# A change to a kernel

A Trainium2 kernel in Tile for eight cores. Each change is traced through the code before it is run; then its result is given, and at the end why.

## The inputs

From the reference program:

~~~python
D_MODEL = 1024
BATCH = 1
SEQ = 512
DEPTH = 2
N_MIXERS = 2
EXPAND = 2
D_INNER = EXPAND * D_MODEL
HEAD_SIZE = 64
N_HEADS = D_INNER // HEAD_SIZE
LORA_DECAY = 64
LORA_A = 64
LORA_V = 32
N_LERP = 6
CONV_WIDTH = 3
N_RWKV = (DEPTH + 1) // 2
N_CONV = DEPTH // 2
RMS_EPS = 1e-6
GN_EPS = 64e-5
L2_EPS = 1e-12
DEPTH_2 = 1
CHUNK = 64
CONV_DIM = D_MODEL // 2
CONV_WIDTH_2 = 31
N_HEADS_2 = 8
HEAD_DIM = 64
ATT_DIM = N_HEADS_2 * HEAD_DIM
QBLOCK = 128
D_FF = ((8 * D_MODEL + 3 * 256 - 1) // (3 * 256)) * 256
EPS = 1e-6
IN_COLS = 2 * CONV_DIM + 3 * ATT_DIM + 2 * D_MODEL
_drawn_inputs = setup_float32
def setup_float32(seed=0):
    out = dict(first_inputs(seed))
    for name, value in second_inputs(seed + 1).items():
        if name != "x":
            out[name + "_2"] = value
    return out
def setup_float32(seed=0):
    import zlib
    import numpy as np
    out = dict(_drawn_inputs(seed))
    spreads = {}
    factors = {'a_w1': 3.381,
     'a_w2': 3.38,
     'a_lnw': 3.843,
     'a_lnb': 3.817,
     'conv_ln_b_2': 5.103,
     'b_conv_branch_2': 2.964,
     'b_norm': 3.903}
    for name, (base, spread) in spreads.items():
        noise = np.random.default_rng([zlib.crc32(name.encode()), seed]).standard_normal(out[name].shape)
        drawn = base * np.exp(spread * noise) if base else spread * noise
        out[name] = __import__('jax').numpy.asarray(drawn.astype(out[name].dtype))
    for name, factor in factors.items():
        out[name] = (out[name] * factor).astype(out[name].dtype)
    return out
def setup_inputs():
    return {k: jnp.asarray(v).astype(jnp.bfloat16) for k, v in setup_float32(0).items()}
~~~

## The kernel

This version passes the check below. Parts that the changes do not touch are left out, as marked.

~~~python
import math
from concourse import mybir, bass
from concourse.kernels.custom_comms.mesh import (
    tile_mesh_allgather_device as _ag,
    tile_mesh_alltoall_device as _a2a,
)
BF = mybir.dt.bfloat16
F = mybir.dt.float32
H = mybir.dt.float16
U16 = mybir.dt.uint16
A = mybir.AluOpType
AF = mybir.ActivationFunctionType
G = [list(range(8))]
# ... lines 14 to 26 left out
def bc(ap, n):
    return ap.unsqueeze(len(ap.shape)).broadcast_to(list(ap.shape) + [n])
def bm(ap, n):
    return ap.unsqueeze(1).broadcast_to([ap.shape[0], n] + list(ap.shape[1:]))
def kernel(tc, ins, outs):
    nc = tc.nc
    V, S, P, T = nc.vector, nc.scalar, nc.gpsimd, nc.tensor
    dbg = globals().get("DBG")
    out = outs[0]
    pid_sp = nc.sync.partition_id()
    import contextlib
    es = contextlib.ExitStack()
    with es:
        per = es.enter_context(tc.sbuf_pool(name="per", bufs=1))
# ... lines 41 to 46 stand in the diff
        onesc = per.tile([128, 128], H, name="onesc")
        bones = per.tile([128, 128], H, name="bones")
        P.memset(ones_b[:], 1.0)
        P.memset(ident[:], 0.0)
        P.affine_select(out=ident[:], in_=ident[:], compare_op=A.not_equal, fill=1.0, base=0,
                        pattern=[[-1, 128]], channel_multiplier=1)
        V.tensor_copy(idh[:], ident[:])
        P.memset(bones[:], 0.0)
        P.memset(bones[0:64, 0:64], 1.0)
        P.memset(bones[64:128, 64:128], 1.0)
        P.memset(onesc[:], 0.0)
        P.memset(onesc[0:64, :], 1.0 / 512)
        idst = per.tile([128, 64], BF, name="idst")
        V.tensor_tensor(idst[:], ident[:, 0:64], ident[:, 64:128], A.add)
        eps6 = per.tile([128, 1], F, name="eps6")
        P.memset(eps6[:], 1e-6)
        epsgn = per.tile([128, 1], F, name="epsgn")
        P.memset(epsgn[:], 64e-5)
        lnb17 = per.tile([128, 1], F, name="lnb17")
        P.memset(lnb17[:], 0.5 * 17 * math.log(2.0))
        v1 = per.tile([128, 128], BF, name="v1")
        v1e = per.tile([64, 128], BF, name="v1e")
        v2 = per.tile([35, 128], BF, name="v2")
# ... lines 70 to 72 left out
        win2 = per.tile([128, 8, 1024], BF, name="win2", tag="w16")
        with blk1:
            wa = blk1.enter_context(tc.sbuf_pool(name="wa", bufs=1))
            b1 = blk1.enter_context(tc.sbuf_pool(name="b1", bufs=1))
            xt = wa.tile([128, 4, 1024], BF, name="xt", tag="xt")
            xv = ins["x"][0].rearrange("(n p) d -> n p d", p=128)
# ... lines 79 to 84 left out
            rows(v1e, 0, ins["a_mu"][0].rearrange("j (n p) -> (j n) p", p=128), 48)
            rows(v1e, 48, r128(ins["a_norm"][0]), 8)
            rows(v1e, 56, r128(ins["a_w0"][0]), 2)
            rows(v1e, 58, r128(ins["a_a0"][0]), 2)
            rows(v1e, 60, r128(ins["a_kk"][0]), 2)
            rows(v1e, 62, r128(ins["a_ka"][0]), 2)
            w1c = wa.tile([128, 8, 128], BF, name="w1c", tag="w1c")
            nc.sync.dma_start(out=w1c[:, :, 0:64], in_=ins["a_w1"][0].rearrange("(k p) f -> p k f", p=128))
            nc.sync.dma_start(out=w1c[:, :, 64:128], in_=ins["a_a1"][0].rearrange("(k p) f -> p k f", p=128))
            w2c = wa.tile([128, 256], BF, name="w2c")
            nc.sync.dma_start(out=w2c[0:64, :], in_=ins["a_w2"][0])
            nc.sync.dma_start(out=w2c[64:128, :], in_=ins["a_a2"][0])
            win = wa.tile([128, 4, 8, 256], BF, name="win", tag="win")
            for j in (1, 0, 2, 3):
                nc.sync.dma_start(out=win[:, j, :, :], in_=ins["a_w_in"][0, j].rearrange("(k p) f -> p k f", p=128))
# ... lines 100 to 102 left out
            rows(v1, 56, r128(ins["b_norm"][0]), 8, q_)
            rows(v1, 64, r128(ins["final_norm"]), 8, q_)
            rows(v1, 72, r128(ins["norm_mix_pre_2"]), 8, q_)
            rows(v1, 80, r128(ins["norm_mix_post_2"]), 8, q_)
            rows(v1, 88, r128(ins["norm_ffn_pre_2"]), 8, q_)
            rows(v1, 96, r128(ins["norm_ffn_post_2"]), 8, q_)
            rows(v1, 104, r128(ins["b_conv_branch_2"]), 8, q_)
            rows(v1, 120, r128(ins["a_lnb"][0]), 2, q_)
            rows(v1, 122, ins["b_conv"][0].rearrange("j (n p) -> (j n) p", p=128), 6, q_)
            nc.sync.dma_start(out=v2[0:15, :], in_=ins["conv_dw_w_2"][0:30, :].rearrange("(n two) c -> n (two c)", two=2))
            nc.sync.dma_start(out=v2[15:16, 0:64], in_=ins["conv_dw_w_2"][30:31, :])
            nc.sync.dma_start(out=v2[16:17, 0:64], in_=ins["conv_dw_b_2"].rearrange("(n p) -> n p", p=64))
            nc.sync.dma_start(out=v2[17:25, 0:64], in_=ins["conv_ln_g_2"].rearrange("(n p) -> n p", p=64))
            nc.sync.dma_start(out=v2[25:33, 0:64], in_=ins["conv_ln_b_2"].rearrange("(n p) -> n p", p=64))
            nc.sync.dma_start(out=v2[33:35, :], in_=ins["a_rk"][0].rearrange("(n two) c -> n (two c)", two=2))
            rows(v1, 112, r128(ins["a_lnw"][0]), 2, q_)
            nc.sync.dma_start(out=x1sb[:], in_=ins["x"][0].rearrange("(n p) d -> p n d", p=128)[:, :, bass.ds(pid_sp * 128, 128)])
            wout1 = per.tile([128, 16, 128], BF, name="wout1")
            nc.sync.dma_start(out=wout1[:], in_=ins["a_w_out"][0].rearrange("(k p) f -> p k f", p=128))
            bw = ins["b_w_in"][0].rearrange("(k p) (j n) -> p k j n", p=128, j=4)
            for j in (2, 0, 3, 1):
                nc.sync.dma_start(out=win2[:, :, 256 * j:256 * j + 256], in_=bw[:, :, j, bass.ds(pid_sp * 256, 256)])
            wout2 = per.tile([128, 16, 128], BF, name="wout2")
            nc.sync.dma_start(out=wout2[:], in_=ins["b_w_out"][0].rearrange("(k p) f -> p k f", p=128))
            w3 = per.tile([128, 8, 576], BF, name="w3", tag="w3")
            w3s = ins["w_in_2"].rearrange("(k p) n -> p k n", p=128)
            c0 = 0
            for base, n in ((0, 64), (512, 64), (1024, 64), (1536, 64), (2048, 64), (2560, 128), (3584, 128)):
                nc.sync.dma_start(out=w3[:, :, c0:c0 + n], in_=w3s[:, :, bass.ds(pid_sp * n + base, n)])
                c0 += n
            wd = ins["w_ffn_down_2"].rearrange("(r q) n -> q r n", q=352)
            wdn0 = per.tile([128, 8, 1024], BF, name="wdn0")
            nc.sync.dma_start(out=wdn0[:], in_=wd[0:128])
# ... lines 136 to 145 left out
            one1 = per.tile([128, 1], F, name="one1")
            P.memset(one1[:], 1.0)
            dml = per.tile([128, 1], F, name="dml")
            def table(f):
                S.activation(dml[:], one1[:], f)
            table(AF.Abs_reciprocal_sqrt)
            vec = per.tile([128, 128], F, name="vec")
            vece = per.tile([128, 64], F, name="vece")
            vec2 = per.tile([128, 35], F, name="vec2")
            xTo = per.tile([128, 512], BF, name="xTo")
            vb = bank(BF, "vb")
            T.transpose(vb[:, 0:64], v1e[:], ident[0:64, 0:64])
# ... lines 158 to 161 left out
            P.tensor_tensor(w1s[:, :, 0:64], w1c[:, :, 0:64], bc(vmu[:, 8:16], 64), A.mult)
            P.tensor_tensor(w1s[:, :, 64:128], w1c[:, :, 64:128], bc(vmu[:, 32:40], 64), A.mult)
# ... lines 164 to 166 left out
            def scale_w(j, eng):
                ws[j] = wa.tile([128, 8, 256], H, name=f"ws{j}", tag=wtag[j])
                if eng is P:
                    P.tensor_tensor(ws[j][:], win[:, j, :, :], bc(vmu[:, 8 * mui[j]:8 * mui[j] + 8], 256), A.mult)
                    return
                for dt in range(8):
                    c = mui[j] * 8 + dt
                    eng.tensor_scalar(ws[j][:, dt, :], win[:, j, dt, :], vece[:, c:c + 1], None, A.mult)
# ... lines 175 to 262 left out
            tha = ct("tha", tag="tha")
# ... lines 264 to 290 left out
            for q in range(2):
# ... lines 292 to 297 left out
                V.tensor_tensor(Lc[:, i4, 1:129], L3[:, i4, :], bc(Lm[:, i4], 128), A.subtract)
                S.activation(PP[:, i4, :], Lc[:, i4, :], AF.Exp)
                S.activation(PI[:, i4, :], Lc[:, i4, 1:129], AF.Exp, scale=-1.0)
                V.tensor_scalar(kr[:, sl], kC[:, sl], vece[:, 60 + q:61 + q], None, A.mult)
                V.tensor_tensor(sq[:, sl], kr[:, sl], kr[:, sl], A.mult)
                V.tensor_scalar(na[:, sl], tha[:, sl], -0.5, -0.5, A.mult, A.add)
                V.tensor_scalar(ff[:, sl], tha[:, sl], hka[:, q:q + 1], hka[:, 2 + q:3 + q], A.mult, A.add)
# ... lines 305 to 308 left out
            for q in range(2):
                nb = bank(F, "nb")
                nbs.append(nb)
# ... lines 312 to 315 left out
            for q in range(2):
                V.tensor_scalar(rn[:, 512 * q:512 * q + 512], nbs[q][:], 1e-24, None, A.max)
                S.activation(rn[:, 512 * q:512 * q + 512], rn[:, 512 * q:512 * q + 512], AF.Abs_reciprocal_sqrt)
            for q in range(2):
# ... lines 320 to 324 left out
                S.copy(rC[:, sl], pr[q][:])
                V.tensor_tensor(AR[:, i4, 128:256], c3(rC, q), PP[:, i4, 1:129], A.mult)
                V.tensor_tensor(kt[:, i4, :], c3(kp, q), PI[:, i4, :], A.mult)
            rk = ct("rk", tag="tha")
            table(AF.Silu)
# ... lines 330 to 333 left out
            AK = wa.tile([128, 16, 256], H, name="AK", tag="xt")
            stg = ct("stg", 1024, F, "f4b")
            def score(src, dst, h, cp, dve):
# ... lines 337 to 343 left out
                else:
                    st_ = stg[:, 512 * (cp % 2):512 * (cp % 2) + 512]
                    S.copy(st_, sb[:])
# ... lines 347 to 349 left out
            for g in range(2):
                for h in (2 * g, 2 * g + 1):
# ... lines 352 to 355 left out
                    V.copy_predicated(NN[:, 4 * h:4 * h + 4, :], u16(bm(mN[:], 4)), nb[:].rearrange("p (c t) -> p c t", t=128))
# ... lines 357 to 359 left out
            for q in range(2):
                i4 = slice(4 * q, 4 * q + 4)
                P.tensor_tensor(btp[:, i4, :], bt[:, i4, :], bc(PC[:, i4], 128), A.mult)
                P.tensor_tensor(ktp[:, i4, :], kt[:, i4, :], bc(PC[:, i4], 128), A.mult)
            vT = b1.tile([128, 4, 256], H, name="vT")
            for n in range(4):
                pb = bank(F, "pv")
                for dt in range(8):
                    T.matmul(pb[:, 0:256], hT[:, dt, 2 + 128 * n:130 + 128 * n], win[:, 2, dt, :], start=dt == 0, stop=False)
                for dt in range(8):
                    T.matmul(pb[:, 0:256], xx[:, dt, 128 * n:128 * n + 128], ws[2][:, dt, :], start=False, stop=dt == 7)
                S.copy(vT[:, n, :], pb[:, 0:256])
            XR = b1.tile([128, 16, 128], BF, name="XR", tag="f4c")
            tmB = b1.tile([128, 4, 256], H, name="tmB", tag="tw1")
            tmK = wa.tile([128, 4, 256], H, name="tmK", tag="w1c")
            gs = b1.tile([128, 2, 512], H, name="gs", tag="j2")
            gsl = b1.tile([128, 2, 512], H, name="gsl", tag="j1")
            addT = b1.tile([128, 2, 512], H, name="addT", tag="tkk")
# ... lines 378 to 381 left out
            def fill_tm(c):
                tb = bank(H, "tmb")
                for q in range(2):
                    i = q * 4 + c
                    T.transpose(tb[:, 256 + 128 * q:384 + 128 * q], btp[:, i, :], idh[:])
                    T.transpose(tb[:, 512 + 128 * q:640 + 128 * q], ktp[:, i, :], idh[:])
                S.copy(tmB[:, c, :], tb[:, 256:512])
                S.copy(tmK[:, c, :], tb[:, 512:768])
            def fill_xr(c):
                ta = bank(BF, "tma")
                for q in range(2):
                    T.transpose(ta[:, 128 * q:128 * q + 128], AR[:, q * 4 + c, 0:128], ident[:])
                S.copy(XR[:].rearrange("p (h c) x -> p h c x", c=4)[:, :, c, 0:64],
                       ta[:, 0:256].rearrange("p (h k) -> p h k", k=64))
            def fill_g(q, part):
                if part == 0:
                    gbk[q] = bank(F, "pg")
                for dt in range(4 * (part % 2), 4 * (part % 2) + 4):
                    if part < 2:
                        T.matmul(gbk[q][:], win[:, 3, dt, 128 * q:128 * q + 128], hm(dt), start=dt == 0, stop=False)
                    else:
                        T.matmul(gbk[q][:], ws[3][:, dt, 128 * q:128 * q + 128], xx[:, dt, :], start=False, stop=dt == 7)
                if part == 3:
                    S.activation(gs[:, q, :], gbk[q][:], AF.Silu)
            def fill_late():
                vb = bank(BF, "vb")
                T.transpose(vb[:, 0:128], v1[:], ident[:])
                T.transpose(vb[:, 128:163], v2[:], ident[0:35, 0:35])
                for n in range(4):
                    T.transpose(vb[:, 256 + n * 128:384 + n * 128], x1sb[:, n, :], ident[:])
                S.copy(vec[:], vb[:, 0:128])
                S.copy(vec2[:], vb[:, 128:163])
                S.copy(xTo[:], vb[:, 256:768])
                P.memset(rsel[:], 0.0)
                for q in range(2):
                    P.tensor_tensor(rk[:, 512 * q:512 * q + 512], rC[:, 512 * q:512 * q + 512], kp[:, 512 * q:512 * q + 512], A.mult)
                    for h in range(2):
                        P.tensor_copy(rsel[64 * h:64 * h + 64, 2 * q + h:2 * q + h + 1], vec2[64 * h:64 * h + 64, 33 + q:34 + q])
            def fill_bon():
# ... lines 421 to 424 left out
                                 rsel[:, 2 * q:2 * q + 2], start=True, stop=True)
                S.copy(sbn[:], sbb[:, 0:16])
                P.tensor_tensor(bon[:], vT[:].rearrange("p c (h v) -> p (c h) v", v=64), bc(sbn[:], 64), A.mult)
            def fill_addT():
                tb = bank(H, "btb")
                bon3 = bon[:].rearrange("p (c h) v -> p c (h v)", c=4)
                for q in range(2):
                    for c in range(4):
# ... lines 433 to 439 stand in the diff
                    sy = 8 * g + s
# ... lines 441 to 447 stand in the diff
            def fold_gains():
# ... lines 449 to 458 stand in the diff
            fills = [f for pr_ in zip(fills, gf + [lambda: None]) for f in pr_]
            fills += [lambda c=c: fill_tm(c) for c in range(4)] + [fill_bon]
            fills += [lambda c=c: fill_xr(c) for c in range(4)] + [lambda g=g: fill_av(g) for g in range(2)] + [fill_addT]
            fills = fills[::-1]
            def fill(n):
                for _ in range(n):
                    if fills:
                        fills.pop()()
# ... lines 467 to 469 left out
            for li, b in enumerate(lv):
                last = b == 64
# ... lines 472 to 482 left out
                for s0 in GS:
                    if not last:
# ... lines 485 to 491 left out
                for s0 in GS:
                    zb = bank(F, "zb")
                    T.matmul(zb[:], idh[:], half_cols(TT, s0, 8, b, 1), start=True, stop=False, skip_group_check=True)
                    for s in range(8):
                        T.matmul(zb[:, 64 * s:64 * s + 64], Td[:, s0 + s, :],
                                 half_cols(Yt, s0 + s, 1, b, 1), start=False, stop=s == 7, skip_group_check=True)
                    if not last:
                        zpb = bank(F, "zpb")
                        T.matmul(zpb[:], idh[:], half_cols(Td, s0, 8, b, 0), start=True, stop=False, skip_group_check=True)
                        for s in range(8):
                            T.matmul(zpb[:, 64 * s:64 * s + 64], Yt[:, s0 + s, :],
                                     half_cols(Td, s0 + s, 1, b, 0), start=False, stop=s == 7, skip_group_check=True)
                    S.copy(half_cols(TT, s0, 8, b, 1), m3(zb[:]))
                    if not last:
                        (V.tensor_copy if s0 else S.copy)(half_cols(Td, s0, 8, b, 0), m3(zpb[:]))
                    fill(2)
            fill(100)
            table(AF.Abs_reciprocal_sqrt)
# ... lines 510 to 513 left out
            DD = b1.tile([128, 8, 64], H, name="DD", tag="tnk")
            P.memset(MM[:], 0.0)
            P.memset(BB[:], 0.0)
            P.tensor_tensor(DD[:], bm(idst[:], 8), bc(PC, 64), A.mult)
            fold_gains()
            for h in range(4):
# ... lines 520 to 522 left out
                (S.copy if h % 2 else V.tensor_copy)(WX[:, 4 * h:4 * h + 4, :], wb_[:].rearrange("p (c x) -> p c x", x=128))
            mb = bank(F, "mb")
            for q in range(2):
                gb = bank(F, "gb")
                for c in range(4):
                    for hp in range(2):
# ... lines 529 to 531 left out
                        T.matmul(gb[pp, 128 * c:128 * c + 128], W_, AB[:, 4 * h + c, 128:256], start=True, stop=True)
# ... lines 533 to 538 left out
                for hp in range(2):
                    pp = slice(64 * hp, 64 * hp + 64)
                    S.copy(BB[pp, 4 * q:4 * q + 4, 64 * hp:64 * hp + 64],
                           bb[pp, :].rearrange("p (c k) -> p c k", k=128)[:, :, 64 * hp:64 * hp + 64])
                    V.tensor_tensor(MM[pp, 4 * q:4 * q + 4, 64 * hp:64 * hp + 64], mb[pp, 256 * q:256 * q + 256].rearrange("p (i k) -> p i k", k=64),
                                    DD[pp, 4 * q:4 * q + 4, :], A.add)
                V.tensor_tensor(GG[:, 4 * q:4 * q + 4, :], gb[:].rearrange("p (c t) -> p c t", t=128), AR[:, 4 * q:4 * q + 4, 128:256], A.add)
# ... lines 546 to 551 left out
            for c in range(4):
                yb = bank(F, "yob")
                ybk.append(yb)
                for h in range(4):
                    o = yb[:, 64 * h:64 * h + 64]
                    T.matmul(o, AK[:, 4 * h + c, 128:256], vT[:, c, 64 * h:64 * h + 64], start=h == 0, stop=False, skip_group_check=True)
                    T.matmul(o, AB[:, 4 * h + c, 128:256], WX[:, 4 * h + c, 64:128], start=False, stop=c == 0, skip_group_check=True)
            def chain(c):
                sb = bank(F, "stb")
                for q in range(2):
                    T.matmul(sb[:, 128 * q:128 * q + 128], ident[:], BB[:, 4 * q + c, :], start=True, stop=c == 0)
# ... lines 563 to 566 left out
            for c in range(4):
                yb = ybk[c]
                if c > 0:
                    for q in range(2):
                        T.matmul(yb[:, 128 * q:128 * q + 128], GG[:, 4 * q + c, :], Sst[:, c, q, :], start=False, stop=True, skip_group_check=True)
                if c < 3:
                    chain(c)
                S.copy(yv[:, c, :], yb[:, 0:256])
                S.activation(y2[:, c, :], yb[:, 0:256], AF.Square)
                V.tensor_reduce(s1[:, 4 * c:4 * c + 4], yv[:, c, :].rearrange("p (h v) -> p h v", v=64), mybir.AxisListType.X, A.add)
                V.tensor_reduce(s2[:, 4 * c:4 * c + 4], y2[:, c, :].rearrange("p (h v) -> p h v", v=64), mybir.AxisListType.X, A.add)
# ... lines 578 to 581 left out
            V.scalar_tensor_tensor(var[:], s2[:], 1.0 / 64, var[:], A.mult, A.subtract)
            V.tensor_scalar(var[:], var[:], 0.0, None, A.max)
            S.activation(var[:], var[:], AF.Abs_reciprocal_sqrt, bias=epsgn[:])
            nmr = b1.tile([128, 16], F, name="nmr")
            V.scalar_tensor_tensor(nmr[:], mean[:], -1.0, var[:], A.mult, A.mult)
            yn = b1.tile([128, 4, 256], H, name="yn", tag="tkC")
            for i in (0, 1, 4, 5, 8, 9, 12, 13, 2, 3, 6, 7, 10, 11, 14, 15):
                c, h = i // 4, i % 4
                sl = slice(64 * h, 64 * h + 64)
                if i % 2:
# ... lines 592 to 607 stand in the diff
                for dt in range(8):
                    for i, (w_, r_) in enumerate(parts):
                        T.matmul(b_[:, 64 * dt:64 * dt + 64], w_[:, 128 * dt:128 * dt + 128], r_, start=i == 0, stop=i == n - 1)
                return b_
            def k3(b_):
                return b_[:].rearrange("p (k t) -> p k t", t=64)
            def rstd(pool, src, name, scale=1.0 / 1024):
                q_ = pool.tile([128, 8, 64], BF, name=name + "q", tag="rq")
                S.activation(q_[:], src, AF.Square)
                b_ = bank(F, name + "b")
                for dt in range(8):
                    T.matmul(b_[:, 0:64], ones_b[:], q_[:, dt, :], start=dt == 0, stop=dt == 7)
                r_ = pool.tile([128, 64], F, name=name + "r", tag="rr")
                S.activation(r_[:], b_[:, 0:64], AF.Abs_reciprocal_sqrt, bias=eps6[:], scale=scale)
                return r_
# ... lines 623 to 630 stand in the diff
        l2 = es.enter_context(tc.sbuf_pool(name="l2", bufs=2))
        def norm_to(pool, src, r_, gofs, name, dtype=H):
            g_ = pool.tile([128, 8, 64], F, name=name + "g", tag="rg")
            V.tensor_tensor(g_[:], src, bc(vec[:, gofs:gofs + 8], 64), A.mult)
            h_ = pool.tile([128, 8, 64], dtype, name=name, tag="hh" if dtype == H else name)
            V.tensor_tensor(h_[:], g_[:], bm(r_[:], 8), A.mult)
            return h_
        def stats(src, ws_, name):
            q_ = lt.tile([128, 8, 512], BF, name=name + "q", tag="wd2")
            bs = [bank(F, name + f"b{i}") for i in range(len(ws_))]
            for dt in range(8):
                if dt % 2:
                    V.tensor_tensor(q_[:, dt, :], src[:, dt, :], src[:, dt, :], A.mult)
                else:
                    S.activation(q_[:, dt, :], src[:, dt, :], AF.Square)
            for i, b_ in enumerate(bs):
                for dt in range(8):
                    T.matmul(b_[:], ws_[i](dt), q_[:, dt, :], start=dt == 0, stop=dt == 7)
            return bs
        def projT(w_, hTT, c0, m, name):
            b_ = bank(F, name)
            for dt in range(8):
                T.matmul(b_[0:m, :], w_[:, dt, c0:c0 + m], hTT[:, :, dt, :], start=dt == 0, stop=dt == 7)
            return b_
        def projX(w_, hTT, c0, m, name):
            b_ = bank(F, name)
            for dt in range(8):
# ... lines 658 to 663 stand in the diff
        rA = lt.tile([128, 512], F, name="rA", tag="rA")
        rA2 = lt.tile([128, 512], F, name="rA2", tag="rA2")
        S.activation(rA[:], sA[:], AF.Abs_reciprocal_sqrt, bias=eps6[:], scale=1.0 / 1024)
# ... lines 667 to 675 stand in the diff
            snd2 = l2.tile([128, 512], BF, name=f"snd2{m}", tag="snd2")
            ub = ub0 if m == 0 else projX(win2, xAT, 512 + 128, 128, "ub")
            cb = projX(win2, xAT, 128 * m, 128, "cb")
            uS = lt.tile([128, 512], F, name=f"uS{m}", tag="uS")
            V.tensor_tensor(uS[:], ub[:], rA2[:], A.mult)
            cu = l2.tile([128, 514], H, name=f"cu{m}", tag="cu")
            P.memset(cu[:, 0:2], 0.0)
            V.tensor_tensor(cu[:, 2:514], cb[:], uS[:], A.mult)
            cw = lambda j: vec[:, 122 + 2 * j + m:123 + 2 * j + m]
# ... lines 685 to 688 left out
            V.scalar_tensor_tensor(t2[:], cu[:, 1:513], cw(1), t1[:], A.mult, A.add)
            V.scalar_tensor_tensor(t3[:], cu[:, 2:514], cw(2), t2[:], A.mult, A.add)
            gb = projX(win2, xAT, 768 + 128 * m, 128, "gcb")
            gS = lt.tile([128, 512], F, name=f"gS{m}", tag="gS")
            V.tensor_tensor(gS[:], gb[:], rA[:], A.mult)
            tg = l2.tile([128, 512], H, name=f"tg{m}", tag="tg")
            S.activation(tg[:], gS[:], AF.Silu)
            sgt = lt.tile([128, 512], F, name=f"sgt{m}", tag="sgt")
            P.tensor_tensor(sgt[:], rA[:], tg[:], A.mult)
            V.tensor_tensor(sgt[:], sgt[:], t3[:], A.mult)
            bb = projX(win2, xAT, 256 + 128 * m, 128, "bbb")
            V.tensor_tensor(snd2[:], bb[:], sgt[:], A.mult)
            if m:
                table(AF.Abs_reciprocal_sqrt)
            _ag(tc, rcv2[m], snd2[:], "R p t -> S p R t", replica_groups=G)
        o2 = bank(F, "o2")
        for m in range(2):
            for r in range(8):
# ... lines 707 to 734 stand in the diff
        wdn1 = lt.tile([128, 8, 1024], BF, name="wdn1", tag="wd1")
        V.tensor_copy(wdn1[:, 0, 0:1], r2[:, 0:1])
        nc.sync.dma_start(out=wdn1[:], in_=wd[128:256])
# ... lines 738 to 784 stand in the diff
        mok = lt.tile([128, 128], F, name="mok")
        P.memset(neg1[:], -1.0)
        P.memset(tri[:], -1.0)
        P.affine_select(out=tri[:], in_=tri[:], compare_op=A.is_ge, fill=0.0, base=0, pattern=[[-1, 128]], channel_multiplier=1)
        P.memset(mneg[:], 0.0)
# ... lines 790 to 795 stand in the diff
            zb = bank(F, "zab")
# ... lines 797 to 808 stand in the diff
            ab = bank(F, "argb")
            T.matmul(ab[:, 0:n], kS[:, 128 * j:128 * j + 128], qS[:, 128 * j:512], start=True, stop=False, skip_group_check=True)
            T.matmul(ab[:, 0:128], ident[:], mneg[:], start=False, stop=False, skip_group_check=True)
            for k in range(2):
                T.matmul(ab[:, 0:n], tri[:], spl[j][k][:], start=False, stop=k == 1 and j == 3, skip_group_check=True)
            for i in range(j + 1, 4):
                for k in range(2):
# ... lines 816 to 835 stand in the diff
        V.tensor_tensor(va_[:], mu_[:], mu_[:], A.mult)
        V.tensor_tensor(va_[:], qbk[0:64, 0:64], va_[:], A.subtract)
        V.tensor_scalar(va_[:], va_[:], 0.0, None, A.max)
        S.activation(va_[:], va_[:], AF.Abs_reciprocal_sqrt, bias=eps6[0:64, :])
# ... lines 840 to 857 stand in the diff
        mg = lt.tile([128, 8, 64], H, name="mg")
        V.tensor_tensor(mg[:], cs_[:], as_[:], A.add)
        mx = contract([(wmo[:, k, :], mg[:, k, :]) for k in range(8)], "mx")
        r4 = rstd(l2, k3(mx), "r4")
        xD = norm_to(lt, k3(mx), r4, 80, "xD", F)
        V.tensor_tensor(xD[:], xD[:], xC[:], A.add)
        if dbg:
            dbg(nc, "xD", xD)
        r5 = rstd(l2, xD[:], "r5")
# ... lines 867 to 902 stand in the diff
~~~

## The check

Each version is built for the chip and then run in the instruction-level simulator with its race detector on. The run must end, and the outputs must be finite and agree with the reference within bounds. A version can fail by a data race, a semaphore race, a deadlock, NaN or inf, wrong values, a read of memory that it has not written, or a refusal by the build. The simulator fills memory that was never written with NaN and refuses most reads of bytes that still belong to an earlier tile. Tile gives a tile its slot at its first write; tiles of one tag take their slots in the order in which the code first writes them, while other ready work may be reordered; a deadlock over slots is found when the kernel is built.

## Change 1, to the kernel above

~~~diff
--- before.py
+++ after.py
@@ -41,6 +41,10 @@
         ps = es.enter_context(tc.psum_pool(name="ps", bufs=8))
         def bank(dtype=F, name="bk"):
             return ps.tile([128, 512] if dtype == F else [128, 1024], dtype, tag="bk", name=name)
+        def warm(rhs, n):
+            b_ = bank(F, "warm")
+            for _ in range(n):
+                T.matmul(b_[:], idh[:], rhs, start=True, stop=True)
         ident = per.tile([128, 128], BF, name="ident")
         idh = per.tile([128, 128], H, name="idh")
         ones_b = per.tile([128, 128], BF, name="ones_b")
@@ -433,7 +437,7 @@
                         T.transpose(tb[:, 512 * q + 128 * c:512 * q + 128 * c + 128], bon3[:, c, 128 * q:128 * q + 128], idh[:])
                 for q in range(2):
                     V.scalar_tensor_tensor(addT[:, q, :], tb[:, 512 * q:512 * q + 512], vec[:, 120 + q:121 + q], gs[:, q, :], A.add, A.mult)
-                    P.tensor_tensor(gsl[:, q, :], gs[:, q, :], bc(lnwT[:, q], 512), A.mult)
+                    V.tensor_scalar(gsl[:, q, :], gs[:, q, :], vec[:, 112 + q:113 + q], None, A.mult)
             def fill_av(g):
                 avb = bank(F, "avb")
                 for s in range(8):
@@ -441,7 +445,6 @@
                     h, c = sy // 4, sy % 4
                     T.matmul(avb[:, 64 * s:64 * s + 64], AK[:, sy, 0:128], vT[:, c, 64 * h:64 * h + 64], start=True, stop=True)
                 S.copy(XR[:, 8 * g:8 * g + 8, 64:128], avb[:].rearrange("p (s v) -> p s v", v=64))
-            lnwT = vec[:, 112:114]
             gf3 = per.tile([128, 8], F, name="gf3")
             gf2 = per.tile([128, 8], F, name="gf2")
             gfl = per.tile([128, 8, 128], H, name="gfl")
@@ -449,10 +452,10 @@
                 P.tensor_tensor(gf3[:], vec[:, 64:72], vec[:, 72:80], A.mult)
                 P.tensor_tensor(gf2[:], vec[:, 64:72], vec[:, 64:72], A.mult)
                 for dt in range(8):
-                    P.tensor_scalar(win2[:, dt, :].bitcast(H), win2[:, dt, :], vec[:, 56 + dt:57 + dt], None, A.mult)
+                    V.tensor_scalar(win2[:, dt, :].bitcast(H), win2[:, dt, :], vec[:, 56 + dt:57 + dt], None, A.mult)
                     P.tensor_copy(gfl[:, dt, :], gf2[:, dt:dt + 1].broadcast_to([128, 128]))
                 for dt in range(8):
-                    P.tensor_scalar(w3[:, dt, :].bitcast(H), w3[:, dt, :], gf3[:, dt:dt + 1], None, A.mult)
+                    V.tensor_scalar(w3[:, dt, :].bitcast(H), w3[:, dt, :], gf3[:, dt:dt + 1], None, A.mult)
             fills = [lambda: fill_late()]
             fills += [lambda h=h, cp=cp: score(kt, AK, h, cp, False) for h in range(4) for cp in range(2)]
             gf = [lambda q=q, p=p: fill_g(q, p) for q in range(2) for p in range(4)]
@@ -592,16 +595,17 @@
                     V.tensor_scalar(yn[:, c, sl], yv[:, c, sl], mean[:, i:i + 1], var[:, i:i + 1], A.subtract, A.mult)
                 else:
                     S.activation(yn[:, c, sl], yv[:, c, sl], AF.Identity, bias=nmr[:, i:i + 1], scale=var[:, i:i + 1])
-            snd1 = b1.tile([128, 2, 512], H, name="snd1", tag="tha")
+            snd1 = [b1.tile([128, 512], H, name=f"snd1{q}", tag=("tha", "tnk")[q]) for q in range(2)]
             snt = b1.tile([128, 2, 512], H, name="snt", tag="tkp")
             tb = bank(H, "ytb")
-            rcv1 = wa.tile([128, 8, 2, 512], H, name="rcv1", tag="win")
+            rcv1 = wa.tile([128, 2, 8, 512], H, name="rcv1", tag="win")
             for q in range(2):
                 for c in range(4):
                     T.transpose(tb[:, 512 * q + 128 * c:512 * q + 128 * c + 128], yn[:, c, 128 * q:128 * q + 128], idh[:])
                 V.tensor_tensor(snt[:, q, :], tb[:, 512 * q:512 * q + 512], gsl[:, q, :], A.mult)
-                V.tensor_tensor(snd1[:, q, :], snt[:, q, :], addT[:, q, :], A.add)
-            _ag(tc, rcv1[:], snd1[:], "R p q t -> S p R q t", replica_groups=G)
+                V.tensor_tensor(snd1[q][:], snt[:, q, :], addT[:, q, :], A.add)
+                _ag(tc, rcv1[:, q, :, :], snd1[q][:], "R p t -> S p R t", replica_groups=G)
+            warm(snd1[1][:], 20)
             def contract(parts, name):
                 b_ = bank(F, name)
                 n = len(parts)
@@ -623,8 +627,9 @@
             xA = per.tile([128, 512], F, name="xA")
             xAh = per.tile([128, 512], H, name="xAh")
             o1 = bank(F, "o1")
-            for k in range(16):
-                T.matmul(o1[:], wout1[:, k, :], rcv1[:, k // 2, k % 2, :], start=k == 0, stop=k == 15)
+            for q in range(2):
+                for r in range(8):
+                    T.matmul(o1[:], wout1[:, 2 * r + q, :], rcv1[:, q, r, :], start=q + r == 0, stop=q + r == 8)
             V.tensor_tensor(xAh[:], o1[:], xTo[:], A.add)
             V.tensor_tensor(xA[:], o1[:], xTo[:], A.add)
         lt = es.enter_context(tc.sbuf_pool(name="lt", bufs=1))
@@ -658,6 +663,7 @@
                 T.matmul(b_[0:m, :], w_[:, dt, c0:c0 + m].bitcast(H), hTT[:, dt, :], start=dt == 0, stop=dt == 7)
             return b_
         xAT = lt.tile([128, 8, 512], H, name="xAT", tag="hT")
+        warm(xAh[:], 12)
         _ag(tc, xAT[:], xAh[:], "R p t -> S p R t", replica_groups=G)
         ub0 = projX(win2, xAT, 512, 128, "ub")
         (sA,) = stats(xAT, [lambda dt: ones_b[:]], "sA")
@@ -667,9 +673,11 @@
         V.tensor_tensor(rA2[:], rA[:], rA[:], A.mult)
         table(AF.Silu)
         wbr = lt.tile([128, 8, 1024], BF, name="wbr", tag="wfin")
-        V.tensor_copy(wbr[:, 0, 0:1], rA[:, 0:1])
+        wba = lt.tile([64, 8, 1024], BF, name="wba")
+        V.tensor_copy(wbr[0:64, 0, 0:1], rA[0:64, 0:1])
+        V.tensor_copy(wba[:, 0, 0:1], rA[0:64, 0:1])
         nc.sync.dma_start(out=wbr[0:64, :, :], in_=ins["w_conv_branch_2"].rearrange("(r p) n -> p r n", p=64))
-        nc.sync.dma_start(out=wbr[64:128, :, :], in_=ins["w_att_branch_2"].rearrange("(r p) n -> p r n", p=64))
+        nc.sync.dma_start(out=wba[:], in_=ins["w_att_branch_2"].rearrange("(r p) n -> p r n", p=64))
         rcv2t = lt.tile([128, 2, 8, 512], BF, name="rcv2t", tag="wd1")
         rcv2 = [rcv2t[:, m, :, :] for m in range(2)]
         for m in range(2):
@@ -707,28 +715,25 @@
                 T.matmul(o2[:], wout2[:, 2 * r + m, :], rcv2[m][:, r, :], start=m + r == 0, stop=m + r == 8)
         xBh = lt.tile([128, 512], H, name="xBh")
         V.tensor_tensor(xBh[:], o2[:], xA[:], A.add)
+        warm(xBh[:], 12)
         xBT = lt.tile([128, 8, 512], H, name="xBT", tag="hT")
         _ag(tc, xBT[:], xBh[:], "R p t -> S p R t", replica_groups=G)
         qk = projX(w3, xBT, 128, 128, "qkb")
         vvb = projX(w3, xBT, 256, 64, "vvb")
+        cvb = projX(w3, xBT, 0, 128, "cvb")
         s1_, s2_ = stats(xBT, [lambda dt: ones_b[:], lambda dt: gfl[:, dt, :]], "sB")
         r2 = lt.tile([128, 512], F, name="r2", tag="rA")
         r2q = lt.tile([128, 512], F, name="r2q", tag="rA2")
         rr = lt.tile([128, 512], F, name="rr", tag="lA")
         l2_ = lt.tile([128, 512], F, name="l2_", tag="sgt")
+        gbs = [projX(w3, xBT, 320 + 128 * m, 128, "ggb") for m in range(2)]
+        ggs = [lt.tile([128, 512], F, name=f"gg{m}", tag=("gS", "rA2")[m]) for m in range(2)]
         S.activation(r2[:], s1_[:], AF.Abs_reciprocal_sqrt, bias=eps6[:], scale=1.0 / 1024)
         V.tensor_tensor(r2q[:], r2[:], r2[:], A.mult)
         V.tensor_tensor(l2_[:], s2_[:], r2q[:], A.mult)
         S.activation(l2_[:], l2_[:], AF.Abs_reciprocal_sqrt, bias=eps6[:], scale=1.0 / 1024)
         V.tensor_tensor(rr[:], l2_[:], r2[:], A.mult)
-        table(AF.Silu)
-        xBo = lt.tile([128, 8, 64], H, name="xBo")
-        r2o = lt.tile([128, 64], F, name="r2o")
-        nc.sync.dma_start(out=xBo[:], in_=xBT[:, :, bass.ds(pid_sp * 64, 64)])
-        nc.sync.dma_start(out=r2o[:], in_=r2[:, bass.ds(pid_sp * 64, 64)])
-        xC = norm_to(lt, xBo[:], r2o, 64, "xC", F)
-        if dbg:
-            dbg(nc, "xC", xC)
+        table(AF.Tanh)
         wmo = per.tile([128, 8, 1024], BF, name="wmo", tag="w16")
         V.tensor_copy(wmo[:, 0, 0:1], r2[:, 0:1])
         nc.sync.dma_start(out=wmo[:], in_=ins["w_out_2"].rearrange("(k p) n -> p k n", p=128))
@@ -738,47 +743,20 @@
         wdn2 = lt.tile([128, 8, 1024], BF, name="wdn2", tag="wd2")
         V.tensor_copy(wdn2[0:96, 0, 0:1], r2[0:96, 0:1])
         nc.sync.dma_start(out=wdn2[0:96, :, :], in_=wd[256:352])
-        pay = lt.tile([128, 8, 64], H, name="pay")
-        gts = lt.tile([128, 8, 2, 64], H, name="gts", tag="sn")
         qS = lt.tile([64, 512], H, name="qS")
         kS = lt.tile([64, 512], H, name="kS")
-        V.scalar_tensor_tensor(qS[:], qk[0:64, :], 0.125, rr[0:64, :], A.mult, A.mult)
-        V.tensor_tensor(kS[:], qk[64:128, :], rr[64:128, :], A.mult)
         vS = lt.tile([128, 4, 64], H, name="vS")
         vC = lt.tile([64, 512], H, name="vC")
-        V.tensor_tensor(vC[:], vvb[0:64, :], rr[0:64, :], A.mult)
-        vb_ = bank(H, "vtb")
-        for n in range(4):
-            T.transpose(vb_[:, 64 * n:64 * n + 64], vC[:, 128 * n:128 * n + 128], idh[0:64, 0:64])
-        V.tensor_copy(vS[:], vb_[:, 0:256].rearrange("p (n v) -> p n v", v=64))
-        cvb = projX(w3, xBT, 0, 128, "cvb")
         cvS = lt.tile([128, 512], F, name="cvS", tag="uS")
-        V.tensor_tensor(cvS[:], cvb[:], rr[:], A.mult)
         tcv = lt.tile([64, 512], H, name="tcv")
-        S.activation(tcv[:], cvS[64:128, :], AF.Tanh, scale=0.5)
+        cg = lt.tile([128, 8, 3, 64], H, name="cg", tag="sn")
+        P.memset(cg[64:128, :, 2, :], 0.0)
         up = lt.tile([128, 542], H, name="up")
         P.memset(up[:], 0.0)
-        V.scalar_tensor_tensor(up[0:64, 30:542], tcv[:], 1.0, cvS[0:64, :], A.add, A.mult)
-        V.tensor_copy(up[64:128, 29:541], up[0:64, 30:542])
         dwd = lt.tile([128, 16, 64], H, name="dwd")
         hw = lt.tile([128, 16], F, name="hw")
         V.tensor_scalar(hw[:], vec2[:, 0:16], 0.5, None, A.mult)
         V.tensor_tensor(dwd[:], bm(idst[:], 16), bc(hw[:], 64), A.mult)
-        dcb = bank(F, "dcb")
-        for m in range(16):
-            T.matmul(dcb[0:64, :], dwd[:, m, :], up[:, 2 * m:2 * m + 512], start=m == 0, stop=m == 15)
-        V.tensor_scalar(pay[0:64, :, :], dcb[0:64, :].rearrange("p (s t) -> p s t", t=64), vec2[0:64, 16:17], None, A.add)
-        rgts = lt.tile([128, 8, 2, 64], H, name="rgts")
-        for m in range(2):
-            gb = projX(w3, xBT, 320 + 128 * m, 128, "ggb")
-            gg = lt.tile([128, 512], F, name=f"gg{m}", tag="gS")
-            V.tensor_tensor(gg[:], gb[:], rr[:], A.mult)
-            S.activation(gts[:, :, m, :], gg[:].rearrange("p (s t) -> p s t", t=64), AF.Tanh, scale=0.5)
-        _a2a(tc, rgts[:], gts[:], "R p S q t -> S p R q t", replica_groups=G)
-        wup = per.tile([128, 8, 704], BF, name="wup", tag="w3")
-        wu = ins["w_ffn_up_2"].rearrange("(k p) n -> p k n", p=128)
-        for j in range(2):
-            nc.sync.dma_start(out=wup[:, :, 352 * j:352 * j + 352], in_=wu[:, :, bass.ds(pid_sp * 352 + 2816 * j, 352)])
         tri = lt.tile([128, 128], BF, name="tri")
         neg1 = lt.tile([128, 128], BF, name="neg1")
         mneg = lt.tile([128, 128], BF, name="mneg")
@@ -790,6 +768,11 @@
         P.affine_select(out=mneg[:], in_=mneg[:], compare_op=A.is_ge, fill=-30000.0, base=-1, pattern=[[1, 128]], channel_multiplier=-1)
         P.memset(mok[:], 1.0)
         P.affine_select(out=mok[:], in_=mok[:], compare_op=A.is_ge, fill=0.0, base=-1, pattern=[[1, 128]], channel_multiplier=-1)
+        V.tensor_tensor(cvS[:], cvb[:], rr[:], A.mult)
+        S.activation(tcv[:], cvS[64:128, :], AF.Tanh, scale=0.5)
+        table(AF.Softplus)
+        V.scalar_tensor_tensor(qS[:], qk[0:64, :], 0.125, rr[0:64, :], A.mult, A.mult)
+        V.tensor_tensor(kS[:], qk[64:128, :], rr[64:128, :], A.mult)
         spl = []
         for j in range(4):
             n = 512 - 128 * j
@@ -797,12 +780,31 @@
             T.matmul(zb[:, 0:n], kS[:, 128 * j:128 * j + 128], qS[:, 128 * j:512], start=True, stop=True)
             sp = l2.tile([128, n], F, name=f"sp{j}", tag="ab")
             S.activation(sp[:], zb[:, 0:n], AF.Softplus)
+            if j == 0:
+                V.scalar_tensor_tensor(up[0:64, 30:542], tcv[:], 1.0, cvS[0:64, :], A.add, A.mult)
+                V.tensor_copy(up[64:128, 29:541], up[0:64, 30:542])
             V.tensor_tensor(sp[:, 0:128], sp[:, 0:128], mok[:], A.mult)
             sh = lt.tile([128, n], BF, name=f"sh{j}")
             sl_ = lt.tile([128, n], BF, name=f"sl{j}")
             V.tensor_copy(sh[:], sp[:])
             V.tensor_tensor(sl_[:], sp[:], sh[:], A.subtract)
             spl.append((sh, sl_))
+        table(AF.Tanh)
+        dcb = bank(F, "dcb")
+        for m in range(16):
+            T.matmul(dcb[0:64, :], dwd[:, m, :], up[:, 2 * m:2 * m + 512], start=m == 0, stop=m == 15)
+        V.tensor_tensor(vC[:], vvb[0:64, :], rr[0:64, :], A.mult)
+        vb_ = bank(H, "vtb")
+        for n in range(4):
+            T.transpose(vb_[:, 64 * n:64 * n + 64], vC[:, 128 * n:128 * n + 128], idh[0:64, 0:64])
+        for m in range(2):
+            V.tensor_tensor(ggs[m][:], gbs[m][:], rr[:], A.mult)
+            S.activation(cg[:, :, m, :], ggs[m][:].rearrange("p (s t) -> p s t", t=64), AF.Tanh, scale=0.5)
+        S.activation(cg[0:64, :, 2, :], dcb[0:64, :].rearrange("p (s t) -> p s t", t=64), AF.Identity, bias=vec2[0:64, 16:17])
+        rcg = lt.tile([128, 8, 3, 64], H, name="rcg")
+        _a2a(tc, rcg[:], cg[:], "R p S q t -> S p R q t", replica_groups=G)
+        V.tensor_copy(vS[:], vb_[:, 0:256].rearrange("p (n v) -> p n v", v=64))
+        pay = lt.tile([64, 8, 64], H, name="pay")
         ob = bank(F, "oab")
         for j in range(4):
             n = 512 - 128 * j
@@ -816,20 +818,30 @@
                     T.matmul(ab[:, 128 * (i - j):n], neg1[:], spl[i][k][:], start=False, stop=k == 1 and i == 3, skip_group_check=True)
             aT = l2.tile([128, n], H, name=f"aT{j}", tag="aT")
             S.activation(aT[:], ab[:, 0:n], AF.Exp)
-            T.matmul(ob[64:128, 128 * j:512], vS[:, j, :], aT[:], start=j == 0, stop=j == 3, skip_group_check=True)
-        V.tensor_copy(pay[64:128, :, :], ob[64:128, :].rearrange("p (s t) -> p s t", t=64))
+            T.matmul(ob[0:64, 128 * j:512], vS[:, j, :], aT[:], start=j == 0, stop=j == 3, skip_group_check=True)
+        V.tensor_copy(pay[:], ob[0:64, :].rearrange("p (s t) -> p s t", t=64))
+        rpay = lt.tile([64, 8, 64], H, name="rpay")
+        _a2a(tc, rpay[:], pay[:], "R p S t -> S p R t", replica_groups=G)
+        table(AF.Abs_reciprocal_sqrt)
+        wup = per.tile([128, 8, 704], BF, name="wup", tag="w3")
+        wu = ins["w_ffn_up_2"].rearrange("(k p) n -> p k n", p=128)
+        for j in range(2):
+            nc.sync.dma_start(out=wup[:, :, 352 * j:352 * j + 352], in_=wu[:, :, bass.ds(pid_sp * 352 + 2816 * j, 352)])
+        xBo = lt.tile([128, 8, 64], H, name="xBo")
+        r2o = lt.tile([128, 64], F, name="r2o")
+        nc.sync.dma_start(out=xBo[:], in_=xBT[:, :, bass.ds(pid_sp * 64, 64)])
+        nc.sync.dma_start(out=r2o[:], in_=r2[:, bass.ds(pid_sp * 64, 64)])
+        xC = norm_to(lt, xBo[:], r2o, 64, "xC", F)
         if dbg:
-            dbg(nc, "pay", pay)
-        rpay = lt.tile([128, 8, 64], H, name="rpay")
-        _a2a(tc, rpay[:], pay[:], "R p S t -> S p R t", replica_groups=G)
+            dbg(nc, "xC", xC)
         mbk = bank(F, "mbk")
         for r in range(8):
-            T.matmul(mbk[:, 0:64], onesc[:], rpay[:, r, :], start=r == 0, stop=r == 7)
-        uq = lt.tile([128, 8, 64], H, name="uq")
-        S.activation(uq[:], rpay[:], AF.Square)
+            T.matmul(mbk[0:64, 0:64], onesc[0:64, 0:64], rcg[0:64, r, 2, :], start=r == 0, stop=r == 7)
+        uq = lt.tile([64, 8, 64], H, name="uq")
+        S.activation(uq[:], rcg[0:64, :, 2, :], AF.Square)
         qbk = bank(F, "qbk")
         for r in range(8):
-            T.matmul(qbk[:, 0:64], onesc[:], uq[:, r, :], start=r == 0, stop=r == 7)
+            T.matmul(qbk[0:64, 0:64], onesc[0:64, 0:64], uq[:, r, :], start=r == 0, stop=r == 7)
         mu_ = lt.tile([64, 64], F, name="mu_")
         va_ = lt.tile([64, 64], F, name="va_")
         V.tensor_copy(mu_[:], mbk[0:64, 0:64])
@@ -840,18 +852,18 @@
         table(AF.Silu)
         un = lt.tile([64, 8, 64], F, name="un", tag="gA")
         ul = lt.tile([64, 8, 64], H, name="ul")
-        V.tensor_tensor(un[:], rpay[0:64, :, :], bm(mu_[:], 8), A.subtract)
+        V.tensor_tensor(un[:], rcg[0:64, :, 2, :], bm(mu_[:], 8), A.subtract)
         V.tensor_tensor(un[:], un[:], bm(va_[:], 8), A.mult)
         V.tensor_tensor(un[:], un[:], bc(vec2[0:64, 17:25], 64), A.mult)
         V.tensor_tensor(un[:], un[:], bc(vec2[0:64, 25:33], 64), A.add)
         S.activation(ul[:], un[:], AF.Silu)
         table(AF.Abs_reciprocal_sqrt)
-        ao = contract([(wbr[64:128, r, :], rpay[64:128, r, :]) for r in range(8)], "ao")
         co = contract([(wbr[0:64, r, :], ul[:, r, :]) for r in range(8)], "co")
+        ao = contract([(wba[:, r, :], rpay[:, r, :]) for r in range(8)], "ao")
+        sgc = lt.tile([128, 8, 2, 64], H, name="sgc")
+        V.tensor_scalar(sgc[:], rcg[:, :, 0:2, :], 0.5, 0.5, A.mult, A.add)
         cs_ = lt.tile([128, 8, 64], F, name="cs_", tag="gB")
         V.tensor_tensor(cs_[:], k3(co), bc(vec[:, 104:112], 64), A.add)
-        sgc = lt.tile([128, 8, 2, 64], H, name="sgc")
-        V.tensor_scalar(sgc[:], rgts[:], 0.5, 0.5, A.mult, A.add)
         V.tensor_tensor(cs_[:], cs_[:], sgc[:, :, 0, :], A.mult)
         as_ = lt.tile([128, 8, 64], F, name="as_", tag="gC")
         V.tensor_tensor(as_[:], k3(ao), sgc[:, :, 1, :], A.mult)
@@ -867,36 +879,42 @@
         h4 = norm_to(l2, xD[:], r5, 88, "h4")
         h4T = lt.tile([128, 8, 8, 64], H, name="h4T", tag="hT")
         table(AF.Silu)
+        warm(h4[:].rearrange("p k t -> p (k t)"), 12)
         _ag(tc, h4T[:], h4[:], "R p k t -> S p R k t", replica_groups=G)
-        snd3 = lt.tile([128, 8, 3, 64], H, name="snd3", tag="sn")
-        P.memset(snd3[96:128, :, 2, :], 0.0)
+        s3a = lt.tile([128, 8, 2, 64], H, name="s3a", tag="sn")
+        s3b = lt.tile([96, 8, 64], H, name="s3b")
+        r3a = lt.tile([128, 8, 2, 64], H, name="r3a", tag="rc")
+        r3b = lt.tile([96, 8, 64], H, name="r3b")
+        fo = bank(F, "fo")
+        def down(ws_, rs_, first, last):
+            for dt in range(8):
+                for i, (w_, r_) in enumerate(zip(ws_, rs_)):
+                    T.matmul(fo[:, 64 * dt:64 * dt + 64], w_[:, 128 * dt:128 * dt + 128], r_, start=first and dt + i == 0,
+                             stop=last and i == len(ws_) - 1, skip_group_check=True)
         for j in range(3):
             n = 96 if j == 2 else 128
             gb = projT(wup, h4T, 128 * j, n, "fgb")
             sg = l2.tile([128, 512], H, name=f"fs{j}", tag="sg")
             S.activation(sg[0:n, :], gb[0:n, :], AF.Silu)
             ub = projT(wup, h4T, 352 + 128 * j, n, "fub")
-            V.tensor_tensor(snd3[0:n, :, j, :], ub[0:n, :].rearrange("p (s t) -> p s t", t=64),
+            V.tensor_tensor(s3b[:] if j == 2 else s3a[:, :, j, :], ub[0:n, :].rearrange("p (s t) -> p s t", t=64),
                             sg[0:n, :].rearrange("p (s t) -> p s t", t=64), A.mult)
+            if j == 1:
+                _a2a(tc, r3a[:], s3a[:], "R p S q t -> S p R q t", replica_groups=G)
+        _a2a(tc, r3b[:], s3b[:], "R p S t -> S p R t", replica_groups=G)
         table(AF.Abs_reciprocal_sqrt)
-        rcv3 = lt.tile([128, 8, 3, 64], H, name="rcv3", tag="rc")
-        _a2a(tc, rcv3[:], snd3[:], "R p S q t -> S p R q t", replica_groups=G)
-        parts = []
-        for r in range(8):
-            for j in range(3):
-                n = 96 if j == 2 else 128
-                parts.append(([wdn0, wdn1, wdn2][j][0:n, r, :], rcv3[0:n, r, j, :]))
-        fo = contract(parts, "fo")
+        down([(wdn0, wdn1)[j][:, r, :] for r in range(8) for j in range(2)], [r3a[:, r, j, :] for r in range(8) for j in range(2)], True, False)
+        down([wdn2[0:96, r, :] for r in range(8)], [r3b[:, r, :] for r in range(8)], False, True)
         r6 = rstd(l2, k3(fo), "r6")
         fn = norm_to(lt, k3(fo), r6, 96, "fn", F)
         xE = lt.tile([128, 8, 64], BF, name="xE")
         V.tensor_tensor(xE[:], fn[:], xD[:], A.add)
-        fb = bank(BF, "fb")
-        xo = lt.tile([64, 1024], BF, name="xo")
-        for dt in range(8):
-            T.transpose(fb[0:64, 128 * dt:128 * dt + 128], xE[:, dt, :], ident[:])
-        V.tensor_copy(xo[:, 0:512], fb[0:64, 0:512])
-        S.copy(xo[:, 512:1024], fb[0:64, 512:1024])
-        fin = lt.tile([64, 8, 1024], BF, name="fin", tag="wfin")
-        _ag(tc, fin[:], xo[:], "R p f -> S p R f", replica_groups=G)
-        nc.sync.dma_start(out=out[0].rearrange("(r p) d -> p r d", p=64), in_=fin[:])
+        fin = lt.tile([64, 2, 8, 512], BF, name="fin", tag="wfin")
+        for hf in range(2):
+            fb = bank(BF, "fb")
+            xo = lt.tile([64, 512], BF, name=f"xo{hf}")
+            for dt in range(4):
+                T.transpose(fb[0:64, 128 * dt:128 * dt + 128], xE[:, 4 * hf + dt, :], ident[:])
+            (S.copy if hf else V.tensor_copy)(xo[:], fb[0:64, 0:512])
+            _ag(tc, fin[:, hf, :, :], xo[:], "R p f -> S p R f", replica_groups=G)
+            nc.sync.dma_start(out=out[0].rearrange("(r p) (h d) -> h p r d", p=64, h=2)[hf], in_=fin[:, hf, :, :])
~~~

### Trace

1. Hunks in order.
- `warm(rhs, n)`: one "bk" bank, n matmuls.
- `gsl` and the `win2`/`w3` folds move from P to V; `lnwT` is dropped.
- `snd1` becomes two tiles (tags "tha", "tnk"). `rcv1` is `[128, 2, 8, 512]` with two gathers, and the `o1` loop is reordered.
- `warm` is called on `snd1[1]`, `xAh`, `xBh` and `h4`.
- `wbr` keeps rows 0:64; a new tile `wba [64, 8, 1024]` in `lt` has no tag.
- Projections `cvb` and `gbs` move early; `ggs` uses tags "gS"/"rA2"; the `xC` block moves later.
- `cg`/`rcg` `[128, 8, 3, 64]` replace `gts`/`rgts`. `pay` and `rpay` have 64 rows, and `ob` uses rows 0:64.
- `snd3`/`rcv3` split into `s3a`, `s3b`, `r3a`, `r3b`; `down` accumulates in `fo`; the final gather is split.

2. `warm`: does a bank with no reader block its slot? Its only accessors are its matmuls, so its release follows them. `idh` and each rhs are H, with 512 fp32 columns, one bank. Each matmul has `start=True`, so nothing accumulates. Closed.

3. The folds on V: input and output of `win2[:, dt, :]` are the same bytes at equal width. No partial overlap exists, so the two-port mode cannot overwrite unread data. `gf3` is written by P and read by V in declared operands, which Tile orders. `vec` is written in `fill_late`, popped before `fill_addT`.

4. First gather. `snd1[q]` takes 1024 bytes. "tnk" held `DD`, last read by the `MM` adds; "tha" held `rk`, read by the bonus. Both reads precede in code order. `rcv1` is 2·8·512·2 = 16384 bytes, like `win`. For `o1`: q=0, r=0 uses weight 0 and starts; q=0, r=7 uses 14 and `q + r == 8` is false; q=1, r=7 uses 15 and stops. q=1, r=0 uses weight 1 and `rcv1[:, 1, 0, :]`, formerly `[:, 0, 1, :]`. The indices agree.

5. Banks around `xBT`: `qk`, `vvb`, `cvb`, `s1_`, `s2_` and two `gbs` make seven. `s1_` and `s2_` free after `r2` and `l2_`; `cvb` after `cvS`; `qk` after `qS`, `kS`. The four `zab` banks, `dcb` and `vtb` then find slots, with `vvb` and `gbs` held. `vC` depends only on `vvb` and `rr`, so no cycle appears.

6. Tags: "rA2" holds `r2q`, last read by `l2_`, then `ggs[1]`. "w3" holds `w3` until the `gbs` projections, then `wup`. "hT" holds `xBT` until the `xBo` load, then `h4T`. All follow in first-write order.

7. `cg`: slots 0 and 1 are written on 128 rows by Tanh; slot 2 is written on 64:128 by memset and on 0:64 by Identity. All bytes are written before `_a2a`. `onesc[0:64, 0:64]` is 1/512, matching `rcg[0:64, r, 2, :]`. `ob[0:64, ...]` starts at j=0 over all 512 columns and later columns accumulate. `wba` rows 0:64 pair with `rpay` rows 0:64.

8. `fo`: dt=0, i=0 starts and clears the bank's bits; dt=0, i=1 adds; dt=1, i=0 finds clear bits and overwrites, as the Trainium skill states for a single first matmul per bank. The second `down` has `first=False`, so it adds 96-row products. `s3b` is 96 rows, wholly written at j=2. The output halves `[hf]` give `[64, 8, 512]`, matching `fin[:, hf]`.

9. Space: `wba` adds 8·1024·2 = 16384 bytes per partition, since a 64-row tile saves none of a row's bytes. Does it fit? When `lt` is open, `wa` and `b1` are closed; `per`, `xs`, `l2` and `lt` remain.
`per` and `xs`: "w16" 16384, `wdn0` 16384, "w3" 11264, `wout1` and `wout2` 8192, `gfl` 2048, `xA` 2048, `xAh` 1024, `xTo` 1024, `x1sb` 1024 (its declaration is left out), small tiles about 3300. About 62700.

10. `lt`, large slots: "hT" 8192, "wd1", "wd2", "wfin" and `wba` 65536: 73728.
Six fp32 rows "rA", "rA2", "lA", "uS", "gS", "sgt": 12288, making 86016.
`xBh`, `xBo`, `r2o`, `xC`: 4352. `qS`, `kS`, `vS`, `vC`, `tcv`: 4608. "sn", `up`, `dwd`, `hw`: 6272. Masks 1280. `sh`/`sl`: 5120. `rcg`, `pay`, `rpay`, `uq`: 6144. `mu_`, `va_`: 512. "gA", `ul`, "gB", "gC": 7168. `sgc`, `mg`, `xD`: 5120. `s3b`, "rc", `r3b`: 4096. `fn`, `xE`, two `xo`: 5120. "rg" from `norm_to(lt, ...)`: 2048.
The sum is 137856.

11. `l2`, two slots each: "snd2" 1024, "cu" 1028, "tg" 1024, "ab" 2048, "aT" 1024, "sg" 1024, "rq" 1024, "rr" 256, "rg" 2048, "hh" 1024: about 11520, doubled 23040. The total is about 223600 bytes, without `t1` to `t3`, whose declarations are left out.

12. The Trainium skill's SBUF page gives about 208 KiB usable on trn2 after the descriptor scratch: 212992 bytes. The total exceeds it by about 10 KB. Checked against the earlier version: growth is 16384 (`wba`) + 1024 (`rcg` over `rgts`) + 2048 (`s3b`, `r3b`) − 1024 ("rc") = 18432. The earlier total is about 205200, with some 7800 spare for the unprinted tiles. The passing kernel therefore agrees with that limit, and the changed one does not, unless the full 224 KiB is open to tiles.

13. Weighing: the data flow, banks, tags and indices traced above close. The space total is independent of schedule and is met at build. The forecast is a refusal for lack of SBUF, caused mainly by `wba` taking its own 16 KiB slot beside `wbr`; the uncertainty lies in the exact usable limit.

Verdict before the run: the build refuses it (chance of passing: 42 in 100).

### Result

The version was refused by the build.

~~~text
ValueError: Not enough space for pool "l2" with 22.5625 kb per partition, max_allocated=0 in MemoryType.SB. There was 8.96875 kb per partition left
Pool allocated at kernel.py:718
~~~

## Trying a fix

Steps 9 and 12 found this: pool "l2" needs 22.5625 KB, 8.96875 KB is left, and 13.59375 KB is missing. The untagged `wba` takes 16 KiB. A repair must house both branch weights in `wbr`, without sharing rows between `ul` and `rpay`.

~~~diff
--- before.py
+++ after.py
@@ -674,9 +674,7 @@
         table(AF.Silu)
         wbr = lt.tile([128, 8, 1024], BF, name="wbr", tag="wfin")
-        wba = lt.tile([64, 8, 1024], BF, name="wba")
-        V.tensor_copy(wbr[0:64, 0, 0:1], rA[0:64, 0:1])
-        V.tensor_copy(wba[:, 0, 0:1], rA[0:64, 0:1])
-        nc.sync.dma_start(out=wbr[0:64, :, :], in_=ins["w_conv_branch_2"].rearrange("(r p) n -> p r n", p=64))
-        nc.sync.dma_start(out=wba[:], in_=ins["w_att_branch_2"].rearrange("(r p) n -> p r n", p=64))
+        V.tensor_copy(wbr[:, 0, 0:1], rA[:, 0:1])
+        nc.sync.dma_start(out=wbr[64:128, :, :], in_=ins["w_conv_branch_2"].rearrange("(r p) n -> p r n", p=64))
+        nc.sync.dma_start(out=wbr[0:64, :, :], in_=ins["w_att_branch_2"].rearrange("(r p) n -> p r n", p=64))
         rcv2t = lt.tile([128, 2, 8, 512], BF, name="rcv2t", tag="wd1")
         rcv2 = [rcv2t[:, m, :, :] for m in range(2)]
@@ -852,13 +850,13 @@
         table(AF.Silu)
         un = lt.tile([64, 8, 64], F, name="un", tag="gA")
-        ul = lt.tile([64, 8, 64], H, name="ul")
+        ul = lt.tile([128, 8, 64], H, name="ul")
         V.tensor_tensor(un[:], rcg[0:64, :, 2, :], bm(mu_[:], 8), A.subtract)
         V.tensor_tensor(un[:], un[:], bm(va_[:], 8), A.mult)
         V.tensor_tensor(un[:], un[:], bc(vec2[0:64, 17:25], 64), A.mult)
         V.tensor_tensor(un[:], un[:], bc(vec2[0:64, 25:33], 64), A.add)
-        S.activation(ul[:], un[:], AF.Silu)
+        S.activation(ul[64:128, :, :], un[:], AF.Silu)
         table(AF.Abs_reciprocal_sqrt)
-        co = contract([(wbr[0:64, r, :], ul[:, r, :]) for r in range(8)], "co")
-        ao = contract([(wba[:, r, :], rpay[:, r, :]) for r in range(8)], "ao")
+        co = contract([(wbr[64:128, r, :], ul[64:128, r, :]) for r in range(8)], "co")
+        ao = contract([(wbr[0:64, r, :], rpay[:, r, :]) for r in range(8)], "ao")
         sgc = lt.tile([128, 8, 2, 64], H, name="sgc")
         V.tensor_scalar(sgc[:], rcg[:, :, 0:2, :], 0.5, 0.5, A.mult, A.add)
~~~

Dropping `wba` frees 16 KiB, so 24.96875 KB stands against the 22.5625 KB that "l2" asks for; the 128-row `ul` costs no more bytes per partition. The activation moves rows 0:64 to 64:128, as `tcv` already moves rows the other way, and both products keep matching operand rows. The risk left is a fault that the refusal hid, in the bank slots or the new collectives. Chance of passing: 83 in 100.

The patched version passed the check.

The run confirms that the space now suffices and that the moved rows keep the values right; the patched version was not run on a chip. It cures the fault, and gives up only the separate tile. The figures 22.5625, 8.96875 and so 13.59375 KB come from the message; steps 9 and 12 found the lack of space and the part of `wba` in it, and estimated the rest. "A repair must house both branch weights in `wbr`" is too strong: any 13.59375 KB freed in `per`, `lt` or "l2" would do. Within `wbr`, `ob`, `pay` and `rpay` could move to rows 64:128 instead, with `ul` left in place.

## Why change 1 failed

A pool must fit in what the pools opened before it and still open leave of a partition, as the message shows. The cost there of a tile with a tag of its own is, padding apart, its row bytes for each of the pool's `bufs`, however few rows it has, which comes from the allocator's padding to all partitions. Before the change the attention weights sat in rows 64:128 of `wbr`, in bytes already counted, and `ob`, `pay` and `rpay` used those rows too.

On a chip. The build refuses this version, so no program exists and nothing reaches a chip.

The trace in hindsight. The forecast was right. Steps 9 to 12 decided it. For "l2", step 11 is right to within padding: its items sum to 11524, doubled 23048, and the message's figure is 23104 bytes; padding "cu" from 1028 to 1056 bytes in each of its two slots would account for the 56 bytes between.

Step 12 is too low in "exceeds it by about 10 KB": the shortfall is 13920 bytes, and the sum behind the 10 KB leaves out unprinted tiles, as step 11 says of `t1` to `t3`. Its growth sum, 18432, is right, since `pay` and `rpay` keep their size. Its "about 205200" and "some 7800 spare" are estimates without the unprinted tiles; by the message, the earlier version had 8.96875 + 18 − 22.5625 = 4.40625 KB to spare with every tile counted.

The message names what was left, not the limit, so it does not by itself settle the doubt in step 12. With about 208 KiB usable, `per`, `xs` and `lt` would hold about 203800 bytes, some 3200 above the trace's 200556, which a few unprinted tiles and padding would likely fill; with 224 KiB the gap would be about 19600 bytes, so the smaller limit is the likelier one.

The readings of data flow, banks and tags in steps 2 to 8 were first put to a run in the patched version, which passed. There the pairing at the end of step 7 is between `wbr` rows 0:64 and `rpay`, so that run did not test the pairing with `wba`.

To carry over. When a change moves half the rows of a shared tile into a new untagged tile in a nearly full pool, add its full per-partition bytes to the total, because fewer rows save nothing, and compare with what is left for the pools opened after it.
